# A change to a kernel

A Trainium2 kernel in raw Bass. Each change is traced through the code before it is run; then its result is given, and at the end why.

## The inputs

From the reference program:

~~~python
D_MODEL = 1024
BATCH = 1
SEQ = 256
DEPTH = 1
N_MEM = 256
EPS = 1e-5
NEG = -1e30
BIG = 1e30
N_HEADS_A = 8
N_KV_A = 2
HG_A = N_HEADS_A // N_KV_A
DH_A = 64
CMP_BLOCK = 32
CMP_STRIDE = 16
SUB_PER_CMP = CMP_BLOCK // CMP_STRIDE
SLC_BLOCK = 64
SUB_PER_SLC = SLC_BLOCK // CMP_STRIDE
N_SEL = 16
WINDOW = 512
PHI_HIDDEN = 128
Q_BLOCK = 64
N_HEADS_B = 4
DH_B = 128
CONV_K = 4
CHUNK = 64
NSA_Q = N_HEADS_A * DH_A
NSA_KV = N_KV_A * DH_A
NSA_GATES = 3 * N_HEADS_A
M_INNER = N_HEADS_B * DH_B
IN_COLS = NSA_Q + 6 * NSA_KV + NSA_GATES + 2 * M_INNER + 2 * N_HEADS_B + 2 * D_MODEL
N_HEADS_X = 4
DH_X = D_MODEL // N_HEADS_X
N_EXPERTS = 32
TOP_K = 4
D_FF = D_MODEL
SWIGLU_LIMIT = 7.0
SWIGLU_ALPHA = 1.702
MOE_BLOCK = 256
kernel_name = 'hybrid_nsa_mlstm_moe_block'
~~~

The reference program's inputs, by name, type and shape:

~~~text
x: float32 [1, 256, 1024]
mem: float32 [1, 256, 1024]
g_mix: float32 [1, 1024]
w_in: float32 [1, 1024, 4384]
pe_cmp_k: float32 [1, 32, 64]
pe_cmp_v: float32 [1, 32, 64]
w_phi1_k: float32 [1, 2048, 128]
w_phi2_k: float32 [1, 128, 64]
w_phi1_v: float32 [1, 2048, 128]
w_phi2_v: float32 [1, 128, 64]
w_conv: float32 [1, 4, 512]
b_conv: float32 [1, 512]
w_q_m: float32 [1, 4, 128, 128]
w_k_m: float32 [1, 4, 128, 128]
w_v_m: float32 [1, 4, 128, 128]
b_i: float32 [1, 4]
b_f: float32 [1, 4]
mh_gain: float32 [1, 512]
skip_m: float32 [1, 512]
w_up_a: float32 [1, 512, 1024]
w_up_b: float32 [1, 512, 1024]
w_o_mix: float32 [1, 1024, 1024]
g_x: float32 [1, 1024]
g_mem: float32 [1, 1024]
w_q_x: float32 [1, 1024, 1024]
w_k_x: float32 [1, 1024, 1024]
w_v_x: float32 [1, 1024, 1024]
w_o_x: float32 [1, 1024, 1024]
g_ffn: float32 [1, 1024]
w_router: float32 [1, 1024, 32]
b_router: float32 [1, 32]
w_gu: float32 [1, 32, 1024, 2048]
b_gu: float32 [1, 32, 2048]
w_down: float32 [1, 32, 1024, 1024]
b_down: float32 [1, 32, 1024]
g_final: float32 [1024]
~~~

## The kernel

This version passes the check below. Parts that the changes do not touch are left out, as marked.

~~~python
from contextlib import ExitStack
import concourse.bass as bass
from concourse import mybir
F32 = mybir.dt.float32
I32 = mybir.dt.int32
ALU = mybir.AluOpType
ACT = mybir.ActivationFunctionType
AX = mybir.AxisListType
P = 128
T = 256
TT = T // P
D = 1024
C = D // P
EPS = 1e-5
NEG = -1e30
HA, DA = 8, 64
# ... lines 17 to 20 left out
HM, DM = 4, 128
HX = 4
NE, TOPK = 32, 4
SLOTS = 64
MORE = T // SLOTS - 1
NBLK = NE + T * TOPK // SLOTS - 1
# ... lines 27 to 33 left out
GB0 = GA0 + D
# ... lines 35 to 37 left out
SLOT_N = 6
SLOT_W = 4096
PIECES = ["q", "kcvs", "kwg", "xm", "phik", "phiv", "op", "ga0", "ga1", "gb0", "gb1",
# ... lines 41 to 46 left out
EXPERT_PIECES = ["gu0", "gu1", "gu2", "gu3", "dn0", "dn1"]
HEADS = 3
# ... lines 49 to 81 left out
BANKS = 8
ROUTING = [("rt", 4), ("slot", 5), ("pos", 7), ("cnt", 6), ("rank", 7), ("meta", 6), ("blk", 7)]
def placed_groups():
    at, uses = {}, [0] * BANKS
    for name, b in [(name, i % BANKS) for i, name in enumerate(group_order())] + ROUTING:
        at[name] = (b, uses[b])
        uses[b] += 1
    return at
AT = placed_groups()
YB = 0
GBK, UBK, XBK, ZBK = 4, 5, 6, 7
def program(nc, A, out):
    ctx = ExitStack()
    with ctx:
        def sb(name, shape, dt=F32):
            return ctx.enter_context(nc.sbuf_tensor(name, shape, dt))
        def sem(name):
            return ctx.enter_context(nc.semaphore(name))
        ps = ctx.enter_context(nc.psum_tensor("ps", [P, BANKS, 512], F32))
        ring = sb("ring", [P, SLOT_N, SLOT_W])
        r_x = sb("r_x", [P, TT * D])
        r_odd = [sb(f"r_odd{j}", [P, SLOT_W]) for j in range(HEADS)]
        r_at, r_mem = r_odd[0][:, 0:TT * D], r_odd[0][:, TT * D:SLOT_W]
        r_tp, r_hT = r_odd[1][:, 0:2 * HM * T], r_odd[1][:, 2 * HM * T:SLOT_W]
# ... lines 106 to 131 left out
        def small(n):
            small_at[0] += n
            assert small_at[0] <= 512
            return sm[:, small_at[0] - n:small_at[0]]
        ss, msq, std, rstd = small(8), small(8), small(8), small(8)
        rmaskc = small(2 * CW).rearrange("p (t j) -> p t j", t=TT)
        mmaskc = small(2 * CW).rearrange("p (t j) -> p t j", t=TT)
        gates = small(TT * 3 * HA).rearrange("p (t h b) -> p t h b", t=TT, b=3)
        kcT = small(2 * CW).rearrange("p (g j) -> p g j", g=2)
        bif = small(2)
        cmcol = small(16).rearrange("p (k t h) -> p k t h", k=2, t=TT)
        emcol = small(8).rearrange("p (t h) -> p t h", t=TT)
        nmax = small(4)
        rsum = small(4)
        rinv = small(4)
        fac = small(4)
        cst = small(16)
        den = small(4)
        hsum = small(8)
        hst = small(8)
        brow = small(NE)
        cst2 = small(16)
        lnm = small(8)
# ... lines 155 to 160 stand in the diff
        mem_tok = r_mem.rearrange("p (t d) -> p t d", t=TT)
        vx = mem_tok
        xs = r_xs.rearrange("p (t d) -> p t d", t=TT)
        mqk = r_xs.rearrange("p (h k t) -> p h k t", h=HM, k=2)
        hT = r_hT.rearrange("p (c t) -> p c t", c=C)
        memT = r_memT[:].rearrange("p (c t) -> p c t", c=C)
        oxT = memT
# ... lines 168 to 193 left out
        junk = {"mix": r_hT, "mem": r_memT, "x": r_xs, "ffn": r_xs}
# ... lines 195 to 220 left out
        iota_s = r_q[:, 256:256 + 2 * SLOTS]
        cur = r_q[:, 400:400 + SLOTS]
        bgu_rows = r_ga[:, 0:512]
        bdn_rows = r_so[0:NE, :]
        gfin = r_xmc[:, 0:D]
        odd_slot = [r.rearrange("p (k n) -> p k n", k=2) for r in r_odd]
        x_rows = r_x[:].rearrange("p (t j q k) -> p t j k q", t=TT, j=4, k=2)
        gain_ffn = gain2.unsqueeze(2).broadcast_to([P, C, SLOTS])
        gain_half = [gain2[:, 4 * q:4 * q + 4].unsqueeze(2).broadcast_to([P, 4, 2 * SLOTS]) for q in range(2)]
        xg = r_memT[:].rearrange("p (b c s) -> p b c s", b=2, c=C)
# ... lines 231 to 233 left out
        y_slot = r_kx[:, 1024:1536]
# ... lines 235 to 237 left out
        loaded = [sem(f"loaded{i}") for i in range(SLOT_N)]
        freed = [sem(f"freed{i}") for i in range(SLOT_N)]
        filled = [sem(f"filled{i}") for i in range(BANKS)]
        drained = [sem(f"drained{i}") for i in range(BANKS)]
        vrow_clear, vec_loaded, gmix_loaded = sem("vrow_clear"), sem("vec_loaded"), sem("gmix_loaded")
        x_loaded, mem_loaded = sem("x_loaded"), sem("mem_loaded")
        small_loaded, wm_loaded, x_again, wr_loaded = sem("small_loaded"), sem("wm_loaded"), sem("x_again"), sem("wr_loaded")
        late_loaded, gfin_loaded = sem("late_loaded"), sem("gfin_loaded")
        odd_loaded = [sem(f"odd_loaded{j}") for j in range(HEADS)]
        odd_freed = [sem(f"odd_freed{j}") for j in range(HEADS)]
        consts, p_chain = sem("consts"), sem("p_chain")
        v_chain, a_chain = sem("v_chain"), sem("a_chain")
        sq_done, msq_ready = sem("sq_done"), sem("msq_ready")
        std_ready, xs_ready = sem("std_ready"), sem("xs_ready")
        gate_e, blk_ready, gelu_in = sem("gate_e"), sem("blk_ready"), sem("gelu_in")
        gelu_e, gelu_done = sem("gelu_e"), sem("gelu_done")
        fabs_ready, softp_ready = sem("fabs_ready"), sem("softp_ready")
        rows_ready, em_done = sem("rows_ready"), sem("em_done")
        conv_ready, silu_e, xc_ready = sem("conv_ready"), sem("silu_e"), sem("xc_ready")
        cm_in, cm_e, cm_done = sem("cm_in"), sem("cm_e"), sem("cm_done")
        s_max, s_exp = sem("s_max"), sem("s_exp")
        s_fac, s_prob = sem("s_fac"), sem("s_prob")
        dm_e, var_ready, lstd_ready = sem("dm_e"), sem("var_ready"), sem("lstd_ready")
        hn_ready, merged_ready = sem("hn_ready"), sem("merged_ready")
        cx_max, cx_inv, cx_prob = sem("cx_max"), sem("cx_inv"), sem("cx_prob")
        r_top, r_exp, r_gate = sem("r_top"), sem("r_exp"), sem("r_gate")
        r_ovf, r_sel = sem("r_ovf"), sem("r_sel")
        place_ready, placeg_ready = sem("place_ready"), sem("placeg_ready")
        gathered, xg_ready = sem("gathered"), sem("xg_ready")
# ... lines 267 to 274 stand in the diff
        for n, name in enumerate(PIECES):
            s = n % SLOT_N
            dmas[s] += DMAS.get(name, 1)
            slot_of[name], need[name] = s, 16 * dmas[s]
        eslot = {name: (len(PIECES) + j) % SLOT_N for j, name in enumerate(EXPERT_PIECES)}
        def bank(name):
            return ps[:, AT[name][0], :]
# ... lines 282 to 287 left out
        def is_block(i, n):
            return isinstance(i, int) and i == n
        def wslot(name, rows_, width):
            return ring[:, slot_of[name], 0:rows_ * width].rearrange("p (c n) -> p c n", c=rows_)
# ... lines 292 to 294 left out
        gu_dram = A["w_gu"].rearrange("l e (j p k) n -> (l e) j p k n", k=2, p=P)
        dn_dram = A["w_down"].rearrange("l e (j p k) n -> (l e) j p k n", k=4, p=P)
        more = slice(NE, NE + 16)
        block = ctx.enter_context(nc.Block())
        @block.sync
        def _(sp):
            sp.dma_start(gmix, A["g_mix"][0].rearrange("(c p) -> c p", p=P)).then_inc(gmix_loaded, 16)
            x_dram = A["x"][0].rearrange("(t p) d -> p t d", p=P)
            for t in range(TT):
                sp.dma_start(x_tok[:, t], x_dram[:, t]).then_inc(x_loaded, 16)
            def piece(name):
                s = slot_of[name]
                n = PIECES.index(name)
                if n >= SLOT_N:
                    filled_of(sp, LAST_USE[PIECES[n - SLOT_N]])
# ... lines 310 to 319 left out
                elif name in ("phik", "phiv"):
                    w = wslot(name, CMP_BLOCK, P)
                    src = A["w_phi1_" + name[-1]][0].rearrange("(s d) n -> d s n", d=DA)
                    pairs = [(w[g * DA:(g + 1) * DA], src) for g in range(2)]
# ... lines 324 to 328 left out
                elif name == "ua":
                    pairs = [(wslot(name, PAIRS, D), A["w_up_a"][0].rearrange("(c p) n -> p c n", p=P))]
                elif name == "ub":
                    pairs = [(wslot(name, HM, D), A["w_up_b"][0].rearrange("(c p) n -> p c n", p=P))]
                else:
                    src = {"kx": "w_k_x", "vx": "w_v_x", "om": "w_o_mix", "qx": "w_q_x", "ox": "w_o_x"}[name[:2]]
                    a = 512 * int(name[2])
                    pairs = [(w8, cols(A[src], a, a + 512))]
                for dst, src in pairs:
                    sp.dma_start(dst, src).then_inc(loaded[s], 16)
            piece("q")
            m_dram = A["mem"][0].rearrange("(t p) d -> p t d", p=P)
            for t in range(TT):
                sp.dma_start(mem_tok[:, t], m_dram[:, t]).then_inc(mem_loaded, 16)
            sp.wait_ge(vrow_clear, 1)
            for name, r, n in (("g_x", R_X, C), ("g_mem", R_MEM, C), ("g_ffn", R_FFN, C),
                               ("b_conv", R_BC, HM), ("mh_gain", R_GAIN, HM), ("skip_m", R_SKIP, HM)):
                sp.dma_start(vrow[r:r + n, :], A[name][0].rearrange("(c p) -> c p", p=P)).then_inc(vec_loaded, 16)
            sp.dma_start(vrow[R_WC:R_WC + 4 * HM, :], A["w_conv"][0].rearrange("r (c p) -> (r c) p", p=P))\
                .then_inc(vec_loaded, 16)
            for r, name in ((R_PEK, "pe_cmp_k"), (R_PEV, "pe_cmp_v")):
                for g in range(2):
                    sp.dma_start(vrow[r:r + CMP_BLOCK, g * DA:(g + 1) * DA], A[name][0]).then_inc(vec_loaded, 16)
            for name in ("kcvs", "kwg", "xm"):
                piece(name)
            sp.wait_ge(consts, 1)
            sp.dma_start(bif[0:HM, 0:1], A["b_i"][0].rearrange("(h a) -> h a", a=1)).then_inc(small_loaded, 16)
            sp.dma_start(bif[0:HM, 1:2], A["b_f"][0].rearrange("(h a) -> h a", a=1)).then_inc(small_loaded, 16)
            sp.dma_start(w2[:, 0], A["w_phi2_k"][0]).then_inc(small_loaded, 16)
            sp.dma_start(w2[:, 1], A["w_phi2_v"][0]).then_inc(small_loaded, 16)
            sp.dma_start(brow, A["b_router"].partition_broadcast(P)[:, 0]).then_inc(small_loaded, 16)
            for k, name in enumerate(("w_q_m", "w_k_m", "w_v_m")):
                sp.dma_start(wm[:, k], A[name][0].rearrange("h d e -> d h e")).then_inc(wm_loaded, 16)
            for name in PIECES[4:]:
                piece(name)
            def expert_piece(e, j):
                name = EXPERT_PIECES[j]
                s = eslot[name]
                if j < 4:
                    dst, src = ring[:, s].rearrange("p (k n) -> p k n", k=2), gu_dram[e, j]
                else:
                    dst, src = ring[:, s].rearrange("p (k n) -> p k n", k=4), dn_dram[e, j - 4]
                sp.dma_start(dst, src).then_inc(loaded[s], 16)
            def first_block(part):
                for j in part:
                    filled_of(sp, LAST_USE[PIECES[len(PIECES) + j - SLOT_N]])
                    expert_piece(0, j)
            def odd_half(e, j, k):
                sp.dma_start(odd_slot[j][:, k], gu_dram[e, j][:, k]).then_inc(odd_loaded[j], 16)
            def odd_heads(p):
                for j in range(HEADS):
                    sp.wait_ge(odd_freed[j], p)
                    sp.dma_start(odd_slot[j], gu_dram[p * 2 + 1, j]).then_inc(odd_loaded[j], 16)
            def even_heads(p):
                for j in range(HEADS):
                    sp.wait_ge(freed[eslot[EXPERT_PIECES[j]]], p)
                    expert_piece(p * 2, j)
            def others(i):
                for j in range(HEADS, 6):
                    sp.wait_ge(freed[eslot[EXPERT_PIECES[j]]], i)
                    expert_piece(i, j)
            first_block(range(2))
            filled_of(sp, "pv3")
            odd_half(1, 0, 0)
            filled_of(sp, "ub3")
            odd_half(1, 2, 0)
            first_block(range(2, 4))
            filled_of(sp, "ox3")
# ... lines 397 to 399 left out
            sp.wait_ge(sq_done, 8)
            odd_half(1, 2, 1)
            filled_of(sp, "rt")
            odd_half(1, 1, 1)
            even_heads(1)
            others(1)
            for p in (1, 2):
                odd_heads(p)
                others(p * 2)
                even_heads(p + 1)
                others(p * 2 + 1)
            with sp.Fori(3, NE // 2 - 1) as p:
                others(p * 2)
# ... lines 413 to 421 stand in the diff
                with sp.Fori(NE, nblk) as i:
                    e = sp.value_load(cnt_i[0:1, bass.ds(i - (NE - 1), 1)], min_val=0, max_val=NE - 1)
                    for j in range(6):
# ... lines 425 to 433 stand in the diff
            def link(ins):
                count[0] += 1
                ins.then_inc(p_chain, 1)
                pool.wait_ge(p_chain, count[0])
            pool.memset(vrow[:], 0.0).then_inc(vrow_clear, 1)
            pool.memset(hid_rows, 0.0)
            link(pool.memset(ident[:], 0.0))
# ... lines 441 to 460 left out
            pool.dma_start(x_tok, A["x"][0].rearrange("(t p) d -> p t d", p=P)).then_inc(x_again, 16)
# ... lines 462 to 473 left out
            pool.iota(iota_s, pattern=[[0, 2], [1, SLOTS]], base=0, channel_multiplier=0, allow_small_or_imprecise_dtypes=True)
# ... lines 475 to 482 left out
            pool.dma_start(gfin, A["g_final"].rearrange("(a d) -> a d", a=1).partition_broadcast(P))\
                .then_inc(gfin_loaded, 16)
        @block.scalar
        def _(act):
            count = [0]
            def link(ins):
                count[0] += 1
                ins.then_inc(a_chain, 1)
                act.wait_ge(a_chain, count[0])
            def squares(n, name, src, prefix=None):
                for t in range(TT):
# ... lines 494 to 496 left out
                    nc.scalar.activation(junk[name][:, t * D:(t + 1) * D], src[:, t], ACT.Square,
                                         accum_out=ss[:, 2 * n + t:2 * n + t + 1]).then_inc(sq_done, 1)
                act.wait_ge(msq_ready, n + 1)
                nc.scalar.activation(std[:, 2 * n:2 * n + 2], msq[:, 2 * n:2 * n + 2], ACT.Sqrt).then_inc(std_ready, 1)
            def gained(name, dst, g0, n):
                filled_of(act, name)
                b, _ = AT[name]
                for j in range(2):
                    last = nc.scalar.activation(dst[:, 2 * n + j], bank(name)[:, j * T:(j + 1) * T], ACT.Copy,
                                                scale=vT[:, g0 + 2 * n + j:g0 + 2 * n + j + 1])
                last.then_inc(drained[b], 1)
            def copy(name, dst, src, func=ACT.Copy, **kw):
                filled_of(act, name)
                nc.scalar.activation(dst, src, func, **kw).then_inc(drained[AT[name][0]], 1)
            def square_root_table():
                nc.scalar.activation(warm, warm, ACT.Sqrt)
            act.wait_ge(consts, 1)
            square_root_table()
            act.wait_ge(x_loaded, 32)
            squares(0, "mix", x_tok)
# ... lines 517 to 525 left out
            for half in range(2):
                for g in range(2):
                    nc.scalar.activation(kskw[half * DA:(half + 1) * DA, 1, g], bank("kwvw")[g * DA:(g + 1) * DA, 0:T],
                                         ACT.Copy)
            nc.scalar.activation(vsvw[:, 1], bank("kwvw")[:, T:2 * T].rearrange("p (t e) -> p t e", t=TT), ACT.Copy)\
                .then_inc(drained[AT["kwvw"][0]], 1)
            drained_of(act, "gn")
            nc.scalar.activation(gates[:].rearrange("p t h b -> p (t h b)"),
                                 gates[:].rearrange("p t h b -> p (t h b)"), ACT.Tanh, scale=0.5).then_inc(gate_e, 1)
            copy("xm0", xm[:, 0:2], bank("xm0").rearrange("p (c t) -> p c t", c=2))
            act.wait_ge(fabs_ready, 1)
            link(nc.scalar.activation(rows[:, 3], rows[:, 2], ACT.Exp, scale=-1.0))
            nc.scalar.activation(rows[:, 3], rows[:, 3], ACT.Ln, bias=1.0).then_inc(softp_ready, 1)
            act.wait_ge(conv_ready, 1)
            nc.scalar.activation(r_xc, r_tmp, ACT.Tanh, scale=0.5).then_inc(silu_e, 1)
# ... lines 541 to 543 left out
            copy("op0", so[:, 0], bank("op0"), ACT.Tanh, scale=0.5)
            act.wait_ge(gelu_in, 1)
            nc.scalar.activation(hid2, hid2, ACT.Tanh, scale=0.7978845608028654).then_inc(gelu_e, 1)
            copy("op1", so[:, 1], bank("op1"), ACT.Tanh, scale=0.5)
# ... lines 548 to 550 left out
            nc.scalar.activation(emcol, cmcol[:, 1], ACT.Exp, scale=-1.0).then_inc(em_done, 1)
            def filler(name):
                kind, n = name[:2], int(name[2])
                if kind == "ga":
                    copy(name, sga[:, 2 * n:2 * n + 2], bank(name).rearrange("p (c t) -> p c t", c=2),
                         ACT.Tanh, scale=0.5)
                elif kind == "gb":
                    copy(name, sgb[:, 2 * n:2 * n + 2], bank(name).rearrange("p (c t) -> p c t", c=2),
                         ACT.Tanh, scale=0.5)
                elif kind == "kx":
                    copy(name, kx[:, 2 * n:2 * n + 2], bank(name).rearrange("p (c t) -> p c t", c=2))
            for h in range(HA + 1):
                if h >= 1:
                    copy(f"ta{h - 1}", pT[:, (h - 1) % 2, 0], bank(f"ta{h - 1}"))
                if h < HA:
                    for t in range(TT):
                        act.wait_ge(s_max, 2 * h + t + 1)
                        for b in range(2):
                            last = nc.scalar.activation(pr[:, t, b, 0:P * (t + 1)], pr[:, t, b, 0:P * (t + 1)],
                                                        ACT.Exp, bias=nmax[:, 2 * t + b:2 * t + b + 1],
                                                        accum_out=rsum[:, 2 * t + b:2 * t + b + 1])
# ... lines 572 to 574 left out
                    for t in range(TT):
                        act.wait_ge(s_fac, 2 * h + t + 1)
                        for b in range(2):
                            last = nc.scalar.activation(pr[:, t, b, 0:P * (t + 1)], pr[:, t, b, 0:P * (t + 1)],
                                                        ACT.Copy, scale=fac[:, 2 * t + b:2 * t + b + 1])
                        last.then_inc(s_prob, 1)
                if h == 1:
                    for m in range(HM):
                        filled_of(act, f"mq{m}")
                        nc.scalar.activation(mqk[:, m, 0], bank(f"mq{m}")[:, 0:T], ACT.Copy)
                        nc.scalar.activation(mqk[:, m, 1], bank(f"mq{m}")[:, T:2 * T], ACT.Copy,
                                             scale=float(DM) ** -0.5).then_inc(drained[AT[f"mq{m}"][0]], 1)
                if 2 <= h <= 5:
                    m = h - 2
                    drained_of(act, f"mb{m}")
                    nc.scalar.activation(r_dm[:, (m % 2) * 512:(m % 2) * 512 + 384],
                                         r_dm[:, (m % 2) * 512:(m % 2) * 512 + 384], ACT.Exp,
                                         scale=-1.0).then_inc(dm_e, 1)
                if h == 7:
                    act.wait_ge(var_ready, 1)
                    nc.scalar.activation(hst, lnm, ACT.Sqrt).then_inc(lstd_ready, 1)
# ... lines 596 to 601 left out
            square_root_table()
            squares(2, "x", x_tok, "om")
            copy("qx0", qx[:, 0:2], bank("qx0").rearrange("p (c t) -> p c t", c=2))
            copy("qx1", qx[:, 2:4], bank("qx1").rearrange("p (c t) -> p c t", c=2))
            def cross_exp(h):
                act.wait_ge(cx_max, h + 1)
                for t in range(TT):
                    j = 2 * (h % 2) + t
                    last = nc.scalar.activation(px[h // 2][:, j], bank(f"sx{h}")[:, t * T:(t + 1) * T], ACT.Exp,
                                                bias=nmaxx[:, 2 * h + t:2 * h + t + 1], scale=rs16[:, t:t + 1],
                                                accum_out=rsumx[:, 2 * h + t:2 * h + t + 1])
                last.then_inc(drained[AT[f"sx{h}"][0]], 1)
            def cross_scale(h):
                act.wait_ge(cx_inv, h + 1)
                for t in range(TT):
                    j = 2 * (h % 2) + t
                    last = nc.scalar.activation(px[h // 2][:, j], px[h // 2][:, j], ACT.Copy,
                                                scale=rinvx[:, 2 * h + t:2 * h + t + 1])
# ... lines 620 to 630 left out
            cross_exp(3)
            cross_scale(3)
            for h in range(HX):
                cross_out(h)
            square_root_table()
            squares(3, "ffn", x_tok, "ro")
            act.wait_ge(r_top, 1)
# ... lines 638 to 666 stand in the diff
            def begin(name):
                b, turn = AT[name]
                if turn:
                    pe.wait_ge(drained[b], turn)
                return ps[:, b, :]
            def end(name, ins):
                ins.then_inc(filled[AT[name][0]], 1)
            def weights(name):
                pe.wait_ge(loaded[slot_of[name]], need[name])
            def transpose4(name, src, n):
                o = begin(name)
                for j in range(2):
                    for t in range(TT):
                        last = nc.tensor.transpose(o[:, j * T + t * P:j * T + t * P + P],
                                                   src[:, t, (2 * n + j) * P:(2 * n + j + 1) * P], ident[:])
                end(name, last)
            def feature_group(name, ws, src, kk=C, ready=None):
                o = begin(name)
                for j, w in enumerate(ws):
                    for k in range(kk):
                        if ready and j == 0:
                            ready(k)
                        last = mm(o[:, j * T:(j + 1) * T], w(k), src[:, k, :], start=(k == 0), stop=(k == kk - 1))
                return last
            def token_part(o, w, n, src, t, ready=None):
                for k in range(C):
                    if ready:
                        ready(k)
                    last = mm(o, src[:, k, t * P:(t + 1) * P], w[:, k, 0:n], start=(k == 0), stop=(k == C - 1))
# ... lines 696 to 793 left out
            def filler(name):
# ... lines 795 to 798 left out
                if kind in ("ga", "gb"):
                    src = hT
                else:
                    src = memT
# ... lines 803 to 806 left out
                else:
                    j = 2 * (n % 2)
                    last = feature_group(name, [stationary(w, j), stationary(w, j + 1)], src)
                end(name, last)
            for h in range(HA + 1):
# ... lines 812 to 886 left out
                if h >= 2 and h % 2 == 0:
# ... lines 888 to 893 left out
                    vg = slice(g * DA, (g + 1) * DA)
# ... lines 895 to 912 left out
            for n in range(4):
                w = wslot("ua", PAIRS, D)
# ... lines 915 to 918 left out
                w = wslot("ub", HM, D)
                end(f"ub{n}", feature_group(f"ub{n}", [stationary(w, 2 * n), stationary(w, 2 * n + 1)], ybT, HM))
            def token_group(prefix, piece_name, src, n, t, ready):
                weights(f"{piece_name}{n}")
                name = f"{prefix}{n}_{t}"
                end(name, token_part(begin(name), wslot(f"{piece_name}{n}", C, 512), 512, src, t, ready))
            def project_and_turn(prefix, piece_name, src, turned, ready):
                token_group(prefix, piece_name, src, 0, 0, ready)
                token_group(prefix, piece_name, src, 0, 1, ready)
                token_group(prefix, piece_name, src, 1, 0, ready)
                drained_of(pe, f"{prefix}0_0")
                drained_of(pe, f"{prefix}0_1")
                transpose4(f"{turned}0", x_tok, 0)
                transpose4(f"{turned}1", x_tok, 1)
                token_group(prefix, piece_name, src, 1, 1, ready)
                drained_of(pe, f"{prefix}1_0")
                drained_of(pe, f"{prefix}1_1")
                transpose4(f"{turned}2", x_tok, 2)
                transpose4(f"{turned}3", x_tok, 3)
# ... lines 938 to 990 left out
            for t in range(TT):
                for n in range(2):
                    b = YB + 2 * t + n
                    drained_of(pe, [name for name in AT if AT[name][0] == b][-1])
                    mm(ps[:, b, :], ident[:], x_tok[:, t, n * 512:(n + 1) * 512], start=True, stop=False,
# ... lines 996 to 1002 left out
            def gather_half(buf, q):
                for c in range(4):
                    for t in range(TT):
                        last = mm(ps[:, buf, c * P:(c + 1) * P], x_rows[:, t, 2 * q + c // 2, c % 2],
                                  place[:, t], start=(t == 0), stop=(t == 1))
                last.then_inc(gathered, 1)
            def gather_late():
                for c in range(C):
                    for t in range(TT):
                        last = mm(ps[:, XBK, c * SLOTS:(c + 1) * SLOTS], x_rows[:, t, c // 2, c % 2],
                                  place[:, t, 0:SLOTS], start=(t == 0), stop=(t == 1))
                last.then_inc(gathered, 1)
            def scatter():
                for t in range(TT):
                    for n in range(2):
# ... lines 1018 to 1024 stand in the diff
                              skip_group_check=True)
                return last
            def slots_by_expert():
                o = begin("pos")
                mm(o[0:NE, 0:T], mask[:, 0], strict, start=True, stop=False)
                mm(o[0:NE, P:T], mask[:, 1], strict[:, 0:P], start=False, stop=True)
                for t in range(TT):
# ... lines 1032 to 1053 left out
                    mm(o[:, t * 16:(t + 1) * 16], ones[0:NE, 0:P], blkoff[:, more], start=False, stop=True)
                    last = mm(o[:, (2 + t) * 16:(3 + t) * 16], gateT[:, t * P:(t + 1) * P], blksel[:, more],
                              start=True, stop=True)
                end("blk", last)
            def down_biases():
                drained_of(pe, "cnt")
                for t in range(TT):
# ... lines 1061 to 1072 stand in the diff
                for b in range(2):
                    for n in range(2):
# ... lines 1075 to 1084 stand in the diff
                    last.then_inc(odd_freed[j] if odd and j < HEADS else freed[eslot[EXPERT_PIECES[j]]], 1)
                    after(j)
            def turn_places():
                for t in range(TT):
                    last = nc.tensor.transpose(ps[:, GBK, t * P:(t + 1) * P], placeg[:, t], ident[:])
                last.then_inc(pt_done, 1)
            def turn_hidden():
# ... lines 1092 to 1101 stand in the diff
            def tables(j):
                if j == 0:
                    slots_by_expert()
                    gates_and_counts()
                elif j == 1:
                    further_ranks()
                elif j == 2:
# ... lines 1109 to 1113 left out
            def expert_block(i, pair, buf, odd, with_tables=False):
                pe.wait_ge(xg_ready, pair * 2 + 2)
                if with_tables:
                    pe.wait_ge(yslot_ready, i)
                gate_up(lambda kk: xg[:, buf, kk, odd * SLOTS:(odd + 1) * SLOTS], i, pair, odd,
                        tables if with_tables else lambda j: None)
                if not is_block(i, 0):
                    pe.wait_ge(yslot_ready, i)
# ... lines 1122 to 1126 left out
                if not (is_block(i, NE - 2) or is_block(i, NE - 1)):
                    pe.wait_ge(place_ready, pair + 2)
                    pe.wait_ge(xg_ready, i + 2)
                    gather_half(XBK, odd)
                pe.wait_ge(h_ready, i + 1)
                turn_hidden()
                if not is_block(i, NE - 1):
                    pe.wait_ge(cur_ready, i + 2)
                    pe.wait_ge(scat_ready, i + 1)
                    biases()
                pe.wait_ge(hT_ready, i + 1)
                down(i, odd)
            def late_block(i):
                pe.wait_ge(place_ready, i - (NE // 2 - 1))
                gather_late()
# ... lines 1142 to 1155 stand in the diff
            def four_blocks(n, tables_in=None):
                for e in range(4):
                    expert_block(n * 4 + e, n * 2 + e // 2, e // 2, e % 2, e == tables_in)
            for name in group_order()[-BANKS:]:
                if AT[name][0] in (XBK, ZBK):
                    drained_of(pe, name)
            drained_of(pe, "rt")
# ... lines 1163 to 1165 left out
            gather_half(ZBK, 1)
            pe.wait_ge(late_loaded, 16 * 6)
            pe.wait_ge(cur_ready, 1)
            biases()
            four_blocks(0)
            with pe.Fori(1, 6) as n:
                four_blocks(n)
# ... lines 1173 to 1178 stand in the diff
            with pe.If(nblk > NE):
                with pe.Fori(NE, nblk) as i:
                    late_block(i)
        @block.vector
        def _(dve):
            count = [0]
            V = nc.vector
            def link(ins):
                count[0] += 1
                ins.then_inc(v_chain, 1)
                dve.wait_ge(v_chain, count[0])
            def drain(name, ins):
                ins.then_inc(drained[AT[name][0]], 1)
            def norm(n, src, dst):
                dve.wait_ge(sq_done, 2 * n + 2)
                V.tensor_scalar(msq[:, 2 * n:2 * n + 2], ss[:, 2 * n:2 * n + 2], 1.0 / D, EPS, ALU.mult, ALU.add)\
                    .then_inc(msq_ready, 1)
                dve.wait_ge(std_ready, n + 1)
                link(V.reciprocal(rstd[:, 2 * n:2 * n + 2], std[:, 2 * n:2 * n + 2]))
                for t in range(TT if dst is not None else 0):
                    V.tensor_scalar(dst[:, t], src[:, t], rstd[:, 2 * n + t:2 * n + t + 1], None, ALU.mult)\
                        .then_inc(xs_ready, 1)
            def gained(name, dst, g0, n):
                filled_of(dve, name)
                g = vT[:, g0 + 2 * n:g0 + 2 * n + 2].unsqueeze(2).broadcast_to([P, 2, T])
                drain(name, V.tensor_tensor(dst[:, 2 * n:2 * n + 2],
# ... lines 1205 to 1210 left out
            norm(0, x_tok, xs)
# ... lines 1212 to 1310 left out
            link(V.reciprocal(cst, cst))
# ... lines 1312 to 1329 left out
            for h in range(HA + 1):
# ... lines 1331 to 1335 left out
                if h < HA:
# ... lines 1337 to 1348 left out
                    for t in range(TT):
                        dve.wait_ge(s_exp, 2 * h + t + 1)
                        link(V.reciprocal(rinv[:, 2 * t:2 * t + 2], rsum[:, 2 * t:2 * t + 2]))
# ... lines 1352 to 1357 left out
                if 3 <= h <= 6:
# ... lines 1359 to 1366 left out
                    link(V.reciprocal(den[:, 2:4], den[:, 0:2]))
                    for t in range(TT):
                        last = V.scalar_tensor_tensor(out=hs[:, t, m], in0=num[:, t, 0:DM],
                                                      scalar=den[:, 2 + t:3 + t], in1=so[:, t, m * DM:(m + 1) * DM],
                                                      op0=ALU.mult, op1=ALU.mult,
                                                      accum_out=hsum[:, t * HM + m:t * HM + m + 1])
# ... lines 1373 to 1390 left out
                if h == 6:
# ... lines 1392 to 1399 left out
                    V.tensor_scalar(lnm, lnm, 1.0 / DM, EPS, ALU.mult, ALU.add).then_inc(var_ready, 1)
# ... lines 1401 to 1429 left out
            def residual(prefix, n, t, scale):
# ... lines 1431 to 1433 left out
                drain(name, V.scalar_tensor_tensor(out=xv, in0=bank(name), scalar=scale, in1=xv, op0=ALU.mult,
                                                   op1=ALU.add))
            def residual_and_turned(prefix, scale, turned, g0):
                for n, t in ((0, 0), (0, 1), (1, 0)):
                    residual(prefix, n, t, scale)
                gained(f"{turned}0", hT, g0, 0)
                gained(f"{turned}1", hT, g0, 1)
                residual(prefix, 1, 1, scale)
# ... lines 1442 to 1446 left out
            link(V.tensor_scalar(rs16, rstd[:, 4:6], float(2 * P) ** -0.5, None, ALU.mult))
            def cross_max(h):
                name = f"sx{h}"
                j = slice(2 * h, 2 * h + 2)
# ... lines 1451 to 1454 left out
            def cross_inv(h):
                drained_of(dve, f"sx{h}")
                V.reciprocal(rinvx[:, 2 * h:2 * h + 2], rsumx[:, 2 * h:2 * h + 2]).then_inc(cx_inv, 1)
# ... lines 1458 to 1477 left out
            for t in range(TT):
                last = V.scalar_tensor_tensor(out=lg[:, t], in0=bank("rt")[:, t * NE:(t + 1) * NE],
                                              scalar=rstd[:, 6 + t:7 + t], in1=brow, op0=ALU.mult, op1=ALU.add)
# ... lines 1481 to 1503 left out
            link(V.reciprocal(gsum[:, 2:4], gsum[:, 0:2]))
# ... lines 1505 to 1514 left out
            def pick_expert(i):
                V.tensor_copy(cur, blksel4[:, bass.ds(i, 1)].broadcast_to([P, SLOTS])).then_inc(cur_ready, 1)
            def find_slots(i, experts):
                for e in range(experts):
                    for t in range(TT):
                        last = V.tensor_scalar(place[:, t, e * SLOTS:(e + 1) * SLOTS], iota_s[:, 0:SLOTS],
                                               pos_b[:, t, bass.ds(i + e, 1)], rstd[:, 6 + t:7 + t],
                                               ALU.is_equal, ALU.mult)
                last.then_inc(place_ready, 1)
            def take_half(n, bank_, buf, q):
                dve.wait_ge(gathered, n + 1)
                V.tensor_tensor(xg[:, buf, 4 * q:4 * q + 4], ps[:, bank_, :].rearrange("p (c s) -> p c s", c=4),
                                gain_half[q], ALU.mult).then_inc(xg_ready, 1)
            def take_late(i):
                dve.wait_ge(gathered, i + 1)
                V.tensor_tensor(xg[:, 0, :, 0:SLOTS], ps[:, XBK, :].rearrange("p (c s) -> p c s", c=C), gain_ffn,
                                ALU.mult).then_inc(xg_ready, 1)
            def further_blocks():
# ... lines 1533 to 1541 left out
                for c in range(MORE):
                    last = V.tensor_scalar(ovf[:, c:c + 1], cnt, float(SLOTS * (c + 1)), None, ALU.is_gt)
# ... lines 1544 to 1557 left out
                link(V.tensor_scalar(blkoff[:, more], sel3[:, 0], -float(SLOTS), None, ALU.mult))
                link(V.scalar_tensor_tensor(out=blkoff[:, more], in0=sel3[:, 1], scalar=-float(2 * SLOTS),
                                            in1=blkoff[:, more], op0=ALU.mult, op1=ALU.add))
                V.scalar_tensor_tensor(out=blkoff[:, more], in0=sel3[:, 2], scalar=-float(3 * SLOTS),
# ... lines 1562 to 1575 left out
            def hidden(i):
                dve.wait_ge(freed[eslot["gu3"]], i + 1)
                V.tensor_scalar(gact, ps[:, GBK, :], 7.0, None, ALU.min).then_inc(g_limited, 1)
                V.tensor_scalar(uact, ps[:, UBK, :], -7.0, 7.0, ALU.max, ALU.min).then_inc(g_chain, 1)
# ... lines 1580 to 1586 left out
            def hidden_turned(i):
                dve.wait_ge(ht_done, i + 1)
                V.tensor_copy(hactT.rearrange("p c n s -> p (c n s)"), ps[:, ZBK, :]).then_inc(hT_ready, 1)
            def block_steps(i, buf, odd, with_tables=False):
                if not is_block(i, 0):
                    dve.wait_ge(scat_ready, i)
                places_with_gates(i)
                if not odd and not is_block(i, NE - 2):
                    find_slots(i + 2, 2)
                if with_tables:
                    further_blocks()
                hidden(i)
                if not is_block(i, NE - 1):
                    pick_expert(i + 1)
                if not (is_block(i, NE - 2) or is_block(i, NE - 1)):
                    take_half(i + 2, XBK, 1 - buf, odd)
                hidden_turned(i)
# ... lines 1604 to 1611 left out
            def four_blocks(n, tables_in=None):
                for e in range(4):
                    block_steps(n * 4 + e, e // 2, e % 2, e == tables_in)
            find_slots(0, 2)
            pick_expert(0)
            dve.wait_ge(late_loaded, 16 * 6)
            take_half(0, XBK, 0, 0)
            take_half(1, ZBK, 0, 1)
            four_blocks(0)
            with dve.Fori(1, 6) as n:
# ... lines 1622 to 1642 stand in the diff
        "w_gu", "b_gu", "w_down", "b_down", "g_final"]
def kernel(**inputs):
    import numpy as _np
    import concourse.bacc as _bacc
    from concourse import mybir as _mybir
    from concourse.bass_utils import run_bass_kernel_spmd as _run
    nc = _bacc.Bacc("TRN2", target_bir_lowering=False, num_devices=1)
# ... lines 1650 to 1654 left out
    out = nc.dram_tensor("out_0_dram", (1, T, D), F32, kind="ExternalOutput").ap()
# ... lines 1656 to 1658 left out
~~~

## The check

Each version is built for the chip and then run in the instruction-level simulator with its race detector on. The run must end, and the outputs must be finite and agree with the reference within bounds. A version can fail by a data race, a semaphore race, a deadlock, NaN or inf, wrong values, a read of memory that it has not written, or a refusal by the build. The simulator fills memory that was never written with NaN and refuses most reads of bytes that still belong to an earlier tile. The race detector takes semaphore waits and drains, with what follows from them, as order. Queue order serves between TensorE's matmuls and transposes, except in the row-tile case below; on another engine it does not order a compute instruction's write after an earlier compute instruction's read, whatever the distance. It also counts as data races, when nothing orders them, two engines on one PSUM bank and 32-partition quadrant, reads included; two matmuls from different row tiles of one tiling mode into one bank and quadrant; and two Pool instructions in which different Q7 cores both read or both write the same 16 partitions, the cores being counted from each operand's start partition. A wait on an engine's compute instruction covers its earlier compute instructions. Most reads of SBUF or PSUM bytes last written under another tensor's name are refused, padding included.

## Change 1, to the kernel above

~~~diff
--- before.py
+++ after.py
@@ -155,6 +155,7 @@
         warm = small(1)
         nmaxx, rsumx, rinvx, rs16 = small(8), small(8), small(8), small(2)
         iota_p = small(2)
+        eps_col = small(1)
         gain2 = small(C)
         x_tok = r_x[:].rearrange("p (t d) -> p t d", t=TT)
         pT = r_x[:].rearrange("p (b k n) -> p b k n", b=2, k=2)
@@ -267,8 +268,9 @@
         g_limited, sig_done, h_ready = sem("g_limited"), sem("sig_done"), sem("h_ready")
         cur_ready, ht_done, hT_ready, g_chain = sem("cur_ready"), sem("ht_done"), sem("hT_ready"), sem("g_chain")
         pt_done, scat_ready = sem("pt_done"), sem("scat_ready")
-        yslot_ready, scattered = sem("yslot_ready"), sem("scattered")
-        fin_sq, fin_v, fin_std = sem("fin_sq"), sem("fin_v"), sem("fin_std")
+        yslot_ready, scattered = sem("yslot_ready"), [sem(f"scattered{t}") for t in range(TT)]
+        last_rest = sem("last_rest")
+        eps_ready, fin_std, fin_rstd = sem("eps_ready"), sem("fin_std"), sem("fin_rstd")
         out_ready, out_sem = sem("out_ready"), sem("out_sem")
         slot_of, need = {}, {}
         dmas = [0] * SLOT_N
@@ -413,9 +415,18 @@
                 odd_heads(p)
                 others(p * 2 + 1)
                 even_heads(p + 1)
+            def last_others():
+                for j in range(HEADS, 6):
+                    s = eslot[EXPERT_PIECES[j]]
+                    sp.wait_ge(freed[s], NE - 1)
+                    n = 2 if j < 4 else 4
+                    dst = ring[:, s].rearrange("p (k n) -> p k n", k=n)
+                    src = gu_dram[NE - 1, j] if j < 4 else dn_dram[NE - 1, j - 4]
+                    for k in (0, n // 2):
+                        sp.dma_start(dst[:, k:k + n // 2], src[:, k:k + n // 2]).then_inc(loaded[s], 16)
             others(NE - 2)
             odd_heads(NE // 2 - 1)
-            others(NE - 1)
+            last_others()
             drained_of(sp, "meta")
             nblk = sp.value_load(cnt_i[0:1, 0:1], min_val=NE, max_val=NBLK)
             with sp.If(nblk > NE):
@@ -425,9 +436,11 @@
                         sp.wait_ge(freed[eslot[EXPERT_PIECES[j]]], i - NE // 2 if j < HEADS else i)
                         expert_piece(e, j)
             for t in range(TT):
-                sp.wait_ge(out_ready, t + 1)
-                sp.dma_start(out[0, t * P:(t + 1) * P], x_tok[:, t]).then_inc(out_sem, 16)
-            sp.wait_ge(out_sem, 16 * TT)
+                for n in range(2):
+                    part = slice(n * 512, (n + 1) * 512)
+                    sp.wait_ge(out_ready, 2 * t + n + 1)
+                    sp.dma_start(out[0, t * P:(t + 1) * P, part], x_tok[:, t, part]).then_inc(out_sem, 16)
+            sp.wait_ge(out_sem, 16 * 2 * TT)
         @block.gpsimd
         def _(pool):
             count = [0]
@@ -638,29 +651,34 @@
             for t in range(TT):
                 last = nc.scalar.activation(gexp[:, t], lg[:, t], ACT.Exp, bias=negtop[:, t:t + 1])
             last.then_inc(r_exp, 1)
-            def block_steps(i):
+            def block_steps(i, last=False):
                 act.wait_ge(g_limited, i + 1)
                 nc.scalar.activation(sig, gact, ACT.Sigmoid, scale=1.702).then_inc(sig_done, 1)
                 act.wait_ge(pt_done, i + 1)
                 nc.scalar.activation(scat, ps[:, GBK, 0:T], ACT.Copy).then_inc(scat_ready, 1)
+                if last:
+                    square_root_table()
                 act.wait_ge(freed[eslot["dn1"]], i + 1)
-                nc.scalar.activation(y_slot, ps[:, ZBK, :], ACT.Copy).then_inc(yslot_ready, 1)
+                n = T if last else 512
+                nc.scalar.activation(y_slot[:, 0:n], ps[:, ZBK, 0:n], ACT.Copy).then_inc(yslot_ready, 1)
             block_steps(0)
-            with act.Fori(1, NE) as i:
+            with act.Fori(1, NE - 1) as i:
                 block_steps(i)
+            block_steps(NE - 1, True)
             drained_of(act, "meta")
             nblk = act.value_load(cnt_i[0:1, 0:1], min_val=NE, max_val=NBLK)
             with act.If(nblk > NE):
                 with act.Fori(NE, nblk) as i:
                     block_steps(i)
-            square_root_table()
-            act.wait_ge(scattered, nblk)
-            for t in range(TT):
-                nc.scalar.activation(r_hT[:, t * D:(t + 1) * D],
-                                     ps[:, YB + 2 * t:YB + 2 * t + 2, :].rearrange("p b n -> p (b n)"), ACT.Square,
-                                     accum_out=ss[:, t:t + 1]).then_inc(fin_sq, 1)
-            act.wait_ge(fin_v, 1)
-            nc.scalar.activation(std[:, 0:2], msq[:, 0:2], ACT.Sqrt).then_inc(fin_std, 1)
+                square_root_table()
+            act.wait_ge(eps_ready, 1)
+            for t in range(TT):
+                act.wait_ge(scattered[t], nblk)
+                link(nc.scalar.activation(r_hT[:, t * D:(t + 1) * D],
+                                          ps[:, YB + 2 * t:YB + 2 * t + 2, :].rearrange("p b n -> p (b n)"), ACT.Square,
+                                          accum_out=ss[:, t:t + 1]))
+                nc.scalar.activation(std[:, t:t + 1], ss[:, t:t + 1], ACT.Sqrt, scale=1.0 / D,
+                                     bias=eps_col).then_inc(fin_std, 1)
         @block.tensor
         def _(pe):
             mm = nc.tensor.matmul
@@ -1018,7 +1036,7 @@
                         half = slice(n * SLOTS, (n + 1) * SLOTS)
                         last = mm(ps[:, YB + 2 * t + n, :], scat[half, t * P:(t + 1) * P], y_slot[half, :],
                                   start=False, stop=False, skip_group_check=True)
-                last.then_inc(scattered, 1)
+                    last.then_inc(scattered[t], 1)
             def halves(bk, stationary_, moving, start, stop):
                 for n in range(2):
                     last = mm(ps[n * SLOTS:(n + 1) * SLOTS, bk, :], stationary_, moving(n), start=start, stop=stop,
@@ -1061,12 +1079,16 @@
                     for n in range(2):
                         mm(ps[:, YB + 2 * t + n, :], gateT[:, t * P:(t + 1) * P], bdn_rows[:, n * 512:(n + 1) * 512],
                            start=False, stop=False, skip_group_check=True)
-            def piece_rows(j, uses, odd):
+            def second_half(j, i):
+                if is_block(i, NE - 1) and j >= HEADS:
+                    s = eslot[EXPERT_PIECES[j]]
+                    pe.wait_ge(loaded[s], 16 * NE + 16 * dmas[s] + 16)
+            def piece_rows(j, uses, odd, halves_ahead=0):
                 if odd and j < HEADS:
                     pe.wait_ge(odd_loaded[j], uses * 16 + 32)
                     return lambda k, a: odd_slot[j][:, k, a:a + 512]
                 s = eslot[EXPERT_PIECES[j]]
-                pe.wait_ge(loaded[s], uses * 16 + (16 * dmas[s] + 16))
+                pe.wait_ge(loaded[s], uses * 16 + (16 * dmas[s] + 16 + 16 * halves_ahead))
                 w = ring[:, s].rearrange("p (k n) -> p k n", k=2 if j < 4 else 4)
                 return lambda k, a: w[:, k, a:a + 512]
             def biases():
@@ -1075,10 +1097,12 @@
                         q = 2 * b + n
                         mm(ps[n * SLOTS:(n + 1) * SLOTS, GBK + b, :], cur[q * NE:(q + 1) * NE, :],
                            bgu_rows[q * NE:(q + 1) * NE, :], start=True, stop=False, skip_group_check=True)
-            def gate_up(xs_, i, heads_used, odd, after):
+            def gate_up(xs_, i, heads_used, odd, after, late=0):
                 for j in range(4):
-                    w = piece_rows(j, heads_used if j < HEADS else i, odd)
+                    w = piece_rows(j, heads_used if j < HEADS else i, odd, late if j >= HEADS else 0)
                     for k in range(2):
+                        if k == 1:
+                            second_half(j, i)
                         kk = 2 * j + k
                         for b in range(2):
                             last = halves(GBK + b, xs_(kk), lambda n: w(k, b * D + n * 512), False, kk == 7)
@@ -1092,10 +1116,12 @@
                 for c in range(4):
                     last = nc.tensor.transpose(ps[:, ZBK, c * P:(c + 1) * P], hact_rows[:, c], ident[:])
                 last.then_inc(ht_done, 1)
-            def down(i, odd):
+            def down(i, odd, late=0):
                 for j in range(2):
-                    w = piece_rows(4 + j, i, odd)
+                    w = piece_rows(4 + j, i, odd, late)
                     for k in range(4):
+                        if k == 2:
+                            second_half(4 + j, i)
                         last = halves(ZBK, hactT[:, k, j], lambda n: w(k, n * 512), j == 0 and k == 0,
                                       j == 1 and k == 3)
                     last.then_inc(freed[eslot[EXPERT_PIECES[4 + j]]], 1)
@@ -1142,14 +1168,14 @@
                 pe.wait_ge(cur_ready, i + 1)
                 biases()
                 pe.wait_ge(xg_ready, i + 1)
-                gate_up(lambda kk: xg[:, 0, kk, 0:SLOTS], i, i - NE // 2, False, lambda j: None)
+                gate_up(lambda kk: xg[:, 0, kk, 0:SLOTS], i, i - NE // 2, False, lambda j: None, 1)
                 pe.wait_ge(placeg_ready, i + 1)
                 pe.wait_ge(g_limited, i + 1)
                 turn_places()
                 pe.wait_ge(h_ready, i + 1)
                 turn_hidden()
                 pe.wait_ge(hT_ready, i + 1)
-                down(i, False)
+                down(i, False, 1)
                 pe.wait_ge(yslot_ready, i + 1)
                 pe.wait_ge(scat_ready, i + 1)
                 scatter()
@@ -1173,6 +1199,7 @@
             four_blocks(6, 0)
             four_blocks(7)
             pe.wait_ge(yslot_ready, NE)
+            pe.wait_ge(last_rest, 1)
             pe.wait_ge(scat_ready, NE)
             scatter()
             nblk = pe.value_load(cnt_i[0:1, 0:1], min_val=NE, max_val=NBLK)
@@ -1622,21 +1649,23 @@
                 four_blocks(n)
             four_blocks(6, 0)
             four_blocks(7)
+            V.memset(eps_col, EPS).then_inc(eps_ready, 1)
+            dve.wait_ge(freed[eslot["dn1"]], NE)
+            V.tensor_copy(y_slot[:, T:512], ps[:, ZBK, T:512]).then_inc(last_rest, 1)
             dve.wait_ge(scat_ready, NE)
             nblk = dve.value_load(cnt_i[0:1, 0:1], min_val=NE, max_val=NBLK)
             with dve.If(nblk > NE):
                 with dve.Fori(NE, nblk) as i:
                     late_steps(i)
-            dve.wait_ge(fin_sq, 2)
             dve.wait_ge(gfin_loaded, 16)
-            V.tensor_scalar(msq[:, 0:2], ss[:, 0:2], 1.0 / D, EPS, ALU.mult, ALU.add).then_inc(fin_v, 1)
-            dve.wait_ge(fin_std, 1)
-            V.reciprocal(rstd[:, 0:2], std[:, 0:2]).then_inc(fin_v, 1)
-            dve.wait_ge(fin_v, 2)
-            for t in range(TT):
-                V.scalar_tensor_tensor(out=x_tok[:, t], in0=ps[:, YB + 2 * t:YB + 2 * t + 2, :]
-                                       .rearrange("p b n -> p (b n)"), scalar=rstd[:, t:t + 1], in1=gfin,
-                                       op0=ALU.mult, op1=ALU.mult).then_inc(out_ready, 1)
+            for t in range(TT):
+                dve.wait_ge(fin_std, t + 1)
+                V.reciprocal(rstd[:, t:t + 1], std[:, t:t + 1]).then_inc(fin_rstd, 1)
+                dve.wait_ge(fin_rstd, t + 1)
+                for n in range(2):
+                    part = slice(n * 512, (n + 1) * 512)
+                    V.scalar_tensor_tensor(out=x_tok[:, t, part], in0=ps[:, YB + 2 * t + n, :], scalar=rstd[:, t:t + 1],
+                                           in1=gfin[:, part], op0=ALU.mult, op1=ALU.mult).then_inc(out_ready, 1)
 _INS = ["x", "mem", "g_mix", "w_in", "pe_cmp_k", "pe_cmp_v", "w_phi1_k", "w_phi2_k", "w_phi1_v", "w_phi2_v",
         "w_conv", "b_conv", "w_q_m", "w_k_m", "w_v_m", "b_i", "b_f", "mh_gain", "skip_m", "w_up_a", "w_up_b",
         "w_o_mix", "g_x", "g_mem", "w_q_x", "w_k_x", "w_v_x", "w_o_x", "g_ffn", "w_router", "b_router",
~~~

### Trace

1. Hunks in order.
- `eps_col = small(1)`: one more column of `sm`; `gain2` moves by one.
- Semaphores: `scattered` becomes a list of two; `last_rest`, `eps_ready` and `fin_rstd` are new; `fin_sq` and `fin_v` go.
- SP `last_others()`: pieces gu3, dn0, dn1 of expert 31 come in as two DMAs each, both on `loaded[s]`.
- SP output: four stores instead of two.
- ACT: block 31 peeled; its `y_slot` copy takes columns 0:256; the closing statistics go per t.
- PE: `scattered[t]` per t; `second_half`; `halves_ahead` for late blocks; a wait on `last_rest`.
- DVE: `eps_col` memset, a copy of `ps[:, ZBK, T:512]`, and a closing part per t and n.

2. Space and names. The printed `small` calls, without the three that use CW, come to about 250 of 512, and one more column is small; CW is left out. `eps_col` is written by `V.memset(eps_col, EPS).then_inc(eps_ready, 1)`, and ACT has `act.wait_ge(eps_ready, 1)` before its use as a bias. A [P,1] bias operand is legal for an ACTIVATE. Closed.

3. Counts on `loaded[s]` for j = 3, 4, 5. Let B = 16*dmas[s].
- Experts 0 to 30 bring B + 31*16.
- Expert 31 adds 32, giving B + 33*16.
- `piece_rows` at i = 31 waits for 31*16 + B + 16 = B + 32*16, meant as "first half landed".
- `second_half` waits for 16*32 + B + 16 = B + 33*16, all landed.
- Late block i = 32 waits for 32*16 + B + 16 + 16 = B + 34*16, which is one more DMA.
The totals agree. `is_block(31, NE - 1)` holds since `four_blocks(7)` uses Python integers, and in late blocks i is a register, so `second_half` is idle there.

4. Does B + 32*16 show that the first half has landed? The lines are `for k in (0, n // 2):` and `sp.dma_start(dst[:, k:k + n // 2], src[:, k:k + n // 2]).then_inc(loaded[s], 16)`. Between the two issues there is no wait; the only wait, `sp.wait_ge(freed[s], NE - 1)`, stands before both. So both are in flight on one semaphore. The Trainium skill's DMA page says that each participating engine posts its own +1 as its part lands, that completion is not FIFO per issuing engine, and that with two DMAs sharing a semaphore an intermediate wait can pass early because the later DMA's increments fill the count. Example: 12 engines of half 0 and 4 of half 1 have posted; the semaphore reads B + 31*16 + 16, the PE goes on, and four engines' partitions of half 0 may be stale.

5. Does a later line order the first-half read? In `gate_up` with j = 3, k = 0, the matmuls read `w[:, 0, ...]` right after that wait; `second_half(j, i)` runs only at k == 1. In `down`, k = 0 and 1 are read before `second_half` at k == 2. Nothing closes it. Do the printed older waits take a middle value of two DMAs in flight? `x_loaded` is waited at 32, `odd_loaded` at `uses * 16 + 32`, `late_loaded` at 16*6, and `others(i)` issues one DMA per slot behind a `freed` wait. The middle value is new. This is a wait that different increments can meet, in three slots.

6. The split of `y_slot`. ACT in `block_steps(NE - 1, True)` waits `act.wait_ge(freed[eslot["dn1"]], i + 1)`, i.e. 32, and reads `ps[:, ZBK, 0:n]` with n = 256. DVE waits `dve.wait_ge(freed[eslot["dn1"]], NE)`, also 32, and reads `ps[:, ZBK, T:512]`. Is there an order between the two? ACT's increment `yslot_ready` is not awaited by DVE before the copy, and `last_rest` is awaited only by the PE. Both engines are released by the same `down(31)`. Both read bank 7, all four quadrants. The PSUM page says two engines on one bank and quadrant collide, reads included, disjoint columns too. So a second fault stands: a PSUM bank conflict, after the last down product.

7. PE scatter of block 31 waits `yslot_ready` 32, `last_rest` 1 and `scat_ready` 32, so both halves of `y_slot` are present. Overwriting `y_slot` against the scatter of block 30: its lines are left out in `expert_block`, so that order is not fully visible. In late block 32, ACT writes all 512 columns after `freed` 33, which the PE reaches only after its `last_rest` wait.

8. Closing part. ACT waits `scattered[t]` at nblk; each scatter call gives one increment per t, and there are nblk calls. The Square for t reads banks 2t and 2t+1. While ACT reads banks 2 and 3 for t = 1, DVE reads banks 0 and 1, and the DVE read of t waits `fin_std` t + 1, which follows the Square of that t. The PE writing banks 2 and 3 while ACT reads 0 and 1 does not share a bank. No collision here.

9. Scalars: the Square with accumulator is linked, so Sqrt sees `ss`; `fin_rstd` is waited at t + 1 before `rstd` is used as a scalar. `rstd[:, 0:2]` is written again after the norms; the chain through `fin_std` covers it. `x_tok` is overwritten after `scattered`, which follows the gathers on the PE. SP waits `out_ready` at 2t + n + 1; the increments come from DVE in order, one per half, so unlike DMA increments they are ordered. The final wait is 64 for four stores.

10. Tables: with late blocks `square_root_table()` runs again inside the If; without them it ran in block 31. The waits on `fin_sq` and `fin_v` went together with their increments. No deadlock is visible.

11. Weighing. Two faults stand, both independent of the data. The shared-semaphore wait comes first in the run, at gu3 in block 31, before `down(31)` and so before ACT and DVE meet on ZBK. If the detector took two DMAs of one queue as ordered, the bank 7 conflict would be the failure instead. The forecast is a semaphore race, with the PSUM conflict as the close second.

Verdict before the run: it fails with a semaphore race (chance of passing: 4 in 100).

### Result

The version failed with a semaphore race.

~~~text
SemaphoreRace: PE (I-3786) waits for semaphore $102 loaded2 >= 592, which can be met by SP (I-306) (incremented it to 592) and also by SP (I-307) (incremented it to 608): on hardware the wait may pass after either.
~~~

## Trying a fix

Step 4 found it: `loaded2`'s wait for 592 can be met by SP's I-306 or I-307, the two halves. The three second halves need their own semaphores, and late-block counts drop by 16. Step 6's bank conflict is mended too, with columns T:512 sent to `XBK`.

~~~diff
--- before.py
+++ after.py
@@ -271,4 +271,5 @@
         yslot_ready, scattered = sem("yslot_ready"), [sem(f"scattered{t}") for t in range(TT)]
         last_rest = sem("last_rest")
+        half_loaded = [sem(f"half_loaded{j}") for j in range(HEADS, 6)]
         eps_ready, fin_std, fin_rstd = sem("eps_ready"), sem("fin_std"), sem("fin_rstd")
         out_ready, out_sem = sem("out_ready"), sem("out_sem")
@@ -423,6 +424,6 @@
                     dst = ring[:, s].rearrange("p (k n) -> p k n", k=n)
                     src = gu_dram[NE - 1, j] if j < 4 else dn_dram[NE - 1, j - 4]
-                    for k in (0, n // 2):
-                        sp.dma_start(dst[:, k:k + n // 2], src[:, k:k + n // 2]).then_inc(loaded[s], 16)
+                    for k, landed in ((0, loaded[s]), (n // 2, half_loaded[j - HEADS])):
+                        sp.dma_start(dst[:, k:k + n // 2], src[:, k:k + n // 2]).then_inc(landed, 16)
             others(NE - 2)
             odd_heads(NE // 2 - 1)
@@ -1038,7 +1039,7 @@
                                   start=False, stop=False, skip_group_check=True)
                     last.then_inc(scattered[t], 1)
-            def halves(bk, stationary_, moving, start, stop):
+            def halves(bk, stationary_, moving, start, stop, part=slice(0, 512)):
                 for n in range(2):
-                    last = mm(ps[n * SLOTS:(n + 1) * SLOTS, bk, :], stationary_, moving(n), start=start, stop=stop,
+                    last = mm(ps[n * SLOTS:(n + 1) * SLOTS, bk, part], stationary_, moving(n), start=start, stop=stop,
                               skip_group_check=True)
                 return last
@@ -1082,6 +1083,5 @@
             def second_half(j, i):
                 if is_block(i, NE - 1) and j >= HEADS:
-                    s = eslot[EXPERT_PIECES[j]]
-                    pe.wait_ge(loaded[s], 16 * NE + 16 * dmas[s] + 16)
+                    pe.wait_ge(half_loaded[j - HEADS], 16)
             def piece_rows(j, uses, odd, halves_ahead=0):
                 if odd and j < HEADS:
@@ -1118,4 +1118,7 @@
                 last.then_inc(ht_done, 1)
             def down(i, odd, late=0):
+                parts = [(ZBK, 0, 512)]
+                if is_block(i, NE - 1):
+                    parts = [(ZBK, 0, T), (XBK, T, 512)]
                 for j in range(2):
                     w = piece_rows(4 + j, i, odd, late)
@@ -1123,6 +1126,7 @@
                         if k == 2:
                             second_half(4 + j, i)
-                        last = halves(ZBK, hactT[:, k, j], lambda n: w(k, n * 512), j == 0 and k == 0,
-                                      j == 1 and k == 3)
+                        for bk, a, z in parts:
+                            last = halves(bk, hactT[:, k, j], lambda n: w(k, n * 512)[:, a:z], j == 0 and k == 0,
+                                          j == 1 and k == 3, slice(a, z))
                     last.then_inc(freed[eslot[EXPERT_PIECES[4 + j]]], 1)
             def tables(j):
@@ -1169,5 +1173,5 @@
                 biases()
                 pe.wait_ge(xg_ready, i + 1)
-                gate_up(lambda kk: xg[:, 0, kk, 0:SLOTS], i, i - NE // 2, False, lambda j: None, 1)
+                gate_up(lambda kk: xg[:, 0, kk, 0:SLOTS], i, i - NE // 2, False, lambda j: None)
                 pe.wait_ge(placeg_ready, i + 1)
                 pe.wait_ge(g_limited, i + 1)
@@ -1176,5 +1180,5 @@
                 turn_hidden()
                 pe.wait_ge(hT_ready, i + 1)
-                down(i, False, 1)
+                down(i, False)
                 pe.wait_ge(yslot_ready, i + 1)
                 pe.wait_ge(scat_ready, i + 1)
@@ -1652,5 +1656,5 @@
             V.memset(eps_col, EPS).then_inc(eps_ready, 1)
             dve.wait_ge(freed[eslot["dn1"]], NE)
-            V.tensor_copy(y_slot[:, T:512], ps[:, ZBK, T:512]).then_inc(last_rest, 1)
+            V.tensor_copy(y_slot[:, T:512], ps[:, XBK, T:512]).then_inc(last_rest, 1)
             dve.wait_ge(scat_ready, NE)
             nblk = dve.value_load(cnt_i[0:1, 0:1], min_val=NE, max_val=NBLK)
~~~

The two halves now have different semaphores, so the first-half wait has one source, and late-block counts drop by 16. ACT reads bank 7 while DVE reads bank 6, which is free after the last `take_half`; `last_rest` precedes `gather_late`. The new risks are three more semaphores, the split accumulation groups of block 31, and the left-out order of the block 30 scatter before the `y_slot` writes. They weigh little. Chance of passing: 88 in 100.

The patched version passed the check.

The pass bears out that the first-half and second-half waits have one source each; it was not run on a chip. The first halves stay on `loaded[s]`, and only the second halves have semaphores of their own, `half_loaded`. By the printed lines late block 32 waits for B + 33*16, which is what its own DMA brings; the output does not show whether a late block ran. This cures the fault and keeps both splits, but `down(31)` issues 32 matmuls, not 16, and the `late` and `halves_ahead` parameters stay in the code, always 0. The move to `XBK` was not tested alone, so the bank conflict remains unproven.

## Why change 1 failed

The deciding rule is in the message, "the wait may pass after either", and in the Trainium skill's DMA page, by which two DMAs in flight can fill one count together. Before the change, `others(NE - 1)` issued one DMA per slot behind a `freed` wait, so each value had one source.

A chip would be harmed too: the first-half matmuls could read partitions that have not landed. The page reports such stale reads on trn2.

The trace in hindsight. Step 4 decided it, and step 5, which found no later line that orders the first-half reads, holds as well. So does the arithmetic of step 3.

Step 6's second fault, ACT and DVE both reading bank 7 once `freed[eslot["dn1"]]` reaches 32, was not reported by the failing run. The patched version lacks it, since DVE reads columns T:512 from `XBK`. The PSUM page supports the hazard, but no run shows it. Step 2 left CW out, and step 7's block-30 order rested on left-out lines; the patched version passes with `eps_col` and with both writes to `y_slot`.

To carry over. When one load is split into two DMAs so that compute can start on the first half, check whether both increment the same semaphore. A wait for the middle value shows that the first has landed only if the second's increment is ordered after that wait or after the first's full count.
